# A change to a kernel

A Trainium2 kernel in raw Bass. Each change is traced through the code before it is run; then its result is given, and at the end why.

## The inputs

From the reference program:

~~~python
D_MODEL = 1024
BATCH = 1
SEQ = 512
DEPTH = 2
N_MIXERS = 2
N_SUB = 3
D_FF = 2816
MLSTM_HEADS = 8
MLSTM_DQK = D_MODEL // (2 * MLSTM_HEADS)
MLSTM_DV = D_MODEL // MLSTM_HEADS
MLSTM_CHUNK = 64
CONV_WIDTH = 4
MLSTM_QK_COLS = 2 * MLSTM_HEADS * MLSTM_DQK
MLSTM_V_COLS = MLSTM_HEADS * MLSTM_DV
MLSTM_PROJ = MLSTM_QK_COLS + 2 * MLSTM_V_COLS + 2 * MLSTM_HEADS
DIL_GROUPS = ((128, 1), (512, 4), (2048, 16))
N_GROUPS = len(DIL_GROUPS)
ATTN_HEADS = 8
ATTN_HEAD_DIM = D_MODEL // ATTN_HEADS
ATTN_PROJ = N_GROUPS * 3 * ATTN_HEADS * ATTN_HEAD_DIM
ALPHA = (2 * DEPTH) ** 0.25
BETA = (8 * DEPTH) ** -0.25
LN_EPS = 1e-5
RMS_EPS = 1e-6
N_MLSTM_LAYERS = (DEPTH + 1) // 2
N_ATTN_LAYERS = DEPTH // 2
kernel_name = 'hybrid_mlstm_dilated_attn_macaron_deepnorm_adaln'
_drawn_inputs = setup_inputs
def setup_inputs(seed: int = 0) -> dict:
    key = jax.random.key(seed)
    ks = jax.random.split(key, 20)
    na, nb_ = N_MLSTM_LAYERS, N_ATTN_LAYERS
    x = jax.random.normal(ks[0], (BATCH, SEQ, D_MODEL), jnp.float32)
    c = jax.random.normal(ks[1], (BATCH, D_MODEL), jnp.float32)
    ada_w = _dense(ks[2], D_MODEL, (DEPTH, D_MODEL, N_SUB * 3 * D_MODEL), 0.1)
    ada_b = 0.01 * jax.random.normal(ks[3], (DEPTH, N_SUB * 3 * D_MODEL), jnp.float32)
    ln_g = 1.0 + 0.02 * jax.random.normal(ks[4], (DEPTH, N_SUB, D_MODEL), jnp.float32)
    ln_b = 0.02 * jax.random.normal(ks[5], (DEPTH, N_SUB, D_MODEL), jnp.float32)
    ffn_w_in = _dense(ks[6], D_MODEL, (DEPTH, 2, D_MODEL, 2 * D_FF))
    ffn_w_out = _dense(ks[7], D_FF, (DEPTH, 2, D_FF, D_MODEL), BETA)
    mlstm_w_in = jnp.concatenate([
        _dense(ks[8], D_MODEL, (na, D_MODEL, MLSTM_QK_COLS)),
        _dense(ks[9], D_MODEL, (na, D_MODEL, MLSTM_V_COLS), BETA),
        _dense(ks[10], D_MODEL, (na, D_MODEL, MLSTM_V_COLS + 2 * MLSTM_HEADS)),
    ], axis=-1)
    mlstm_gate_bias = jnp.concatenate([
        0.1 * jax.random.normal(ks[11], (na, MLSTM_HEADS), jnp.float32),
        3.0 + 3.0 * jax.random.uniform(ks[12], (na, MLSTM_HEADS), jnp.float32),
    ], axis=-1)
    mlstm_conv_w = _dense(ks[13], CONV_WIDTH, (na, CONV_WIDTH, MLSTM_QK_COLS))
    mlstm_head_gain = 1.0 + 0.02 * jax.random.normal(ks[14], (na, MLSTM_V_COLS), jnp.float32)
    mlstm_w_out = _dense(ks[15], MLSTM_V_COLS, (na, MLSTM_V_COLS, D_MODEL), BETA)
    qkv_scale = jnp.array([1.0, 1.0, BETA], jnp.float32)[:, None]
    attn_w_in = (_dense(ks[16], D_MODEL, (nb_, D_MODEL, N_GROUPS, 3, ATTN_HEADS * ATTN_HEAD_DIM)) * qkv_scale
                 ).reshape(nb_, D_MODEL, ATTN_PROJ)
    attn_w_out = _dense(ks[17], ATTN_HEADS * ATTN_HEAD_DIM, (nb_, ATTN_HEADS * ATTN_HEAD_DIM, D_MODEL), BETA)
    return {'x': x, 'c': c, 'ada_w': ada_w, 'ada_b': ada_b, 'ln_g': ln_g, 'ln_b': ln_b,
            'ffn_w_in': ffn_w_in, 'ffn_w_out': ffn_w_out, 'mlstm_w_in': mlstm_w_in,
            'mlstm_gate_bias': mlstm_gate_bias, 'mlstm_conv_w': mlstm_conv_w,
            'mlstm_head_gain': mlstm_head_gain, 'mlstm_w_out': mlstm_w_out,
            'attn_w_in': attn_w_in, 'attn_w_out': attn_w_out}
def setup_inputs(seed=0):
    import zlib
    import numpy as np
    out = dict(_drawn_inputs(seed))
    spreads = {}
    factors = {'ada_b': 5.34, 'mlstm_head_gain': 8.0}
    for name, (base, spread) in spreads.items():
        noise = np.random.default_rng([zlib.crc32(name.encode()), seed]).standard_normal(out[name].shape)
        drawn = base * np.exp(spread * noise) if base else spread * noise
        out[name] = __import__('jax').numpy.asarray(drawn.astype(out[name].dtype))
    for name, factor in factors.items():
        out[name] = (out[name] * factor).astype(out[name].dtype)
    return out
~~~

## The kernel

This version passes the check below. Parts that the changes do not touch are left out, as marked.

~~~python
import math
from contextlib import ExitStack
import concourse.bass as bass
from concourse import mybir
F32 = mybir.dt.float32
F32R = mybir.dt.float32r
ALU = mybir.AluOpType
ACT = mybir.ActivationFunctionType
AX = mybir.AxisListType
P = 128
D_MODEL = 1024
SEQ = 512
D_FF = 2816
DEPTH = 2
N_SUB = 3
NLAYERS = DEPTH * N_SUB
HEADS = 8
DQK = 64
KD = D_MODEL // P
NF = D_FF // P
# ... lines 21 to 28 left out
DIL = 4
SCALE = P ** -0.5
MASKED = -1e30
RING = 4
ATT_RING = 3
K_CHUNKS = [(0, 8), (8, 8), (16, 6)]
FFN_UNITS = 2 * NF + len(K_CHUNKS) * KD
MLSTM_UNITS = 4 * KD
HEAD_UNITS = [(0, 0), (0, 1), (1, 0), (1, 1), (2, 0), (2, 1), (0, 2), (1, 2), (2, 2)]
ATT_HEAD_UNITS = len(HEAD_UNITS) * HEADS
FIRST = [0]
for _size in (FFN_UNITS, MLSTM_UNITS, FFN_UNITS, FFN_UNITS, ATT_HEAD_UNITS + KD, FFN_UNITS):
    FIRST.append(FIRST[-1] + _size)
N_UNITS = FIRST[-1]
ATT0, ATT1 = FIRST[4], FIRST[4] + ATT_HEAD_UNITS
# ... lines 44 to 49 stand in the diff
G1_COL, G2_COL = 7 * P, 11 * P
SEG = [0, 512, 896, 1152, 1280]
class Pos:
    def __init__(self, first, step=0, i=None):
        self.first, self.step, self.i = first, step, i
    def __add__(self, n):
        return Pos(self.first + n, self.step, self.i)
    def __sub__(self, n):
        return self + -n
    def __mul__(self, n):
        return Pos(self.first * n, self.step * n, self.i)
    def __floordiv__(self, n):
        assert self.step % n == 0
        return Pos(self.first // n, self.step // n, self.i)
    def __mod__(self, n):
        assert self.step % n == 0
        return self.first % n
    @property
    def at(self):
        return self.i * self.step + self.first if self.step else self.first
def at(first, step, i):
    return Pos(first, step, i) if i is not None else Pos(first)
def pos(x):
    return x if isinstance(x, Pos) else Pos(x)
def wait(eng, sem, count):
    count = pos(count)
    if count.step:
        assert count.first > 0, "a wait in a loop must be for a positive count"
    elif count.first <= 0:
        return
    eng.wait_ge(sem, count.at)
def one(index):
    return bass.ds(pos(index).at, 1)
def slot_of(u):
    u = pos(u)
    return (u - ATT0) % ATT_RING if ATT0 <= u.first < ATT1 else u % RING
def fill_of(u):
    u = pos(u)
    if u.first < ATT0:
        return u // RING + 1
    if u.first < ATT1:
        return (u - ATT0) // ATT_RING + (ATT0 // RING + 1)
    extra = ATT_HEAD_UNITS // ATT_RING if (u - ATT1) % RING < ATT_RING else 0
    return (u - ATT1) // RING + (ATT0 // RING + extra + 1)
def units_before(u):
    u = pos(u)
    if ATT0 + ATT_RING <= u.first < ATT1 + ATT_RING:
        return u - (ATT_RING - 1)
    if u.first == ATT1 + ATT_RING:
        return pos(0)
    return u - (RING - 1)
def trunk(nc, x, c, ada_w, ada_b, ln_g, ln_b, ffn_w_in, ffn_w_out, mlstm_w_in, mlstm_gate_bias,
          mlstm_conv_w, mlstm_head_gain, mlstm_w_out, attn_w_in, attn_w_out, out):
    stack = ExitStack()
    with stack:
        def keep(ctx, name, shape, dt=F32):
            return ctx.enter_context(nc.sbuf_tensor(name, shape, dt))
        def sb(name, shape, dt=F32):
            return keep(stack, name, shape, dt)
        def sem(name):
            return stack.enter_context(nc.semaphore(name))
        xres = sb("xres", [P, KD, SEQ])
        xh = sb("xh", [P, KD, SEQ], F32R)
        xl = sb("xl", [P, KD, SEQ], F32R)
        w_raw = sb("w_raw", [P, RING, KD, P])
        w_hi = sb("w_hi", [P, RING, KD, P], F32R)
        w_lo = sb("w_lo", [P, RING, KD, P], F32R)
        ada_t = sb("ada_t", [P, ADA_RING, CHUNK])
        ada_acc = sb("ada_acc", [P, CHUNK])
        ident = sb("ident", [P, P])
        ones = sb("ones", [P, P])
        cols = sb("cols", [P, 3, P])
        mod = sb("mod", [P, NLAYERS * 3 * KD])
        gate_c = sb("gate_c", [P, NLAYERS * KD])
        mul_c = sb("mul_c", [P, NLAYERS * KD])
        add_c = sb("add_c", [P, NLAYERS * KD])
        cond = sb("cond", [P, KD])
# ... lines 127 to 132 left out
        sq = sb("sq", [P, SEQ])
        st = sb("st", [P, 2, 5, 2])
        with ExitStack() as r:
            duo = keep(r, "duo", [P, 2, SEQ])
        acc = sb("acc", [P, 2, SEQ])
# ... lines 138 to 143 stand in the diff
        with ExitStack() as r:
            sig = keep(r, "sig", [P, HEADS, SEQ])
            qk = keep(r, "qk", [P, KD, SEQ])
            vtok = keep(r, "vtok", [P, NB, D_MODEL])
            with ExitStack() as rr:
# ... lines 149 to 182 left out
        ln_t = acc[:, :, 0:HALF]
        ln_m = ada_acc[:, :].rearrange("p (j q) -> p j q", q=HALF)
        psum = stack.enter_context(nc.psum_tensor("psum", [P, 8, SEQ], F32))
        def y_of(h):
            return yv[:, h, :] if h < 2 else qk[:, h // 2 - 1 + (HEADS // 2) * (h % 2), :]
# ... lines 188 to 199 stand in the diff
        s_sg, s_gu, s_hh, s_hl = sem("silu_gate"), sem("hidden"), sem("hidden_high"), sem("hidden_ready")
        s_z, s_sq, s_acc1, s_acc2 = sem("z_tiles"), sem("z_squares"), sem("z_sums"), sem("zz_sums")
        s_tail = sem("first_half_tiles")
        s_stat, s_mom, s_sd, s_rstd, s_bc = (sem("ln_sums"), sem("ln_moment_steps"), sem("ln_sd"),
                                             sem("ln_rstd"), sem("ln_rows_spread"))
# ... lines 205 to 229 left out
        s_fT, s_fo, s_fo2, s_out = (sem("out_transposed"), sem("out_by_act"), sem("out_by_dve"),
                                    sem("out_stored"))
        ffn_index = {0: 0, 2: 1, 3: 2, 5: 3}
        START = 2
        EV_START = 4
# ... lines 235 to 241 stand in the diff
            return 2 + 4 * n
        def tail(n):
            return 1 if n in ffn_index else 2
        def d0(n):
            return KD - tail(n)
# ... lines 247 to 258 left out
        def cols_of(half):
            return slice(half * HALF, (half + 1) * HALF)
        def tail_units(n):
            return 3 if n in ffn_index else 2
        def lead_limit(n):
            return ATT0 + ATT_RING if n == 3 else min(FIRST[n + 1] + RING, N_UNITS)
# ... lines 265 to 270 left out
        def unit_source(u):
            u = pos(u)
            n = max(k for k in range(NLAYERS) if FIRST[k] <= u.first)
            m = u - FIRST[n]
            if n in ffn_index:
                l, j = n // N_SUB, (n % N_SUB) // 2
                if m.first < 2 * NF:
                    col = (m // 2) * P + (m % 2) * D_FF
                    return w_in_v[l][j][:, :, bass.ds(col.at, P)]
                m = m - 2 * NF
                k0, kt = K_CHUNKS[m % 3]
                return w_out_v[l][j][:, k0:k0 + kt, bass.ds(((m // 3) * P).at, P)]
            if n == 1:
                part = m.first // KD
                col = (m - part * KD) * P + (0, V_COL, O_COL, 0)[part]
                return (ml_in_v, ml_in_v, ml_in_v, ml_out_v)[part][:, :, bass.ds(col.at, P)]
            if m.first >= ATT_HEAD_UNITS:
# ... lines 288 to 291 left out
        def ada_share(c0, d):
            if d == 0:
                return c0 + NF // 2, range(KD)
            return c0 + NF // 2 + 1 + (d - 1) // 3, (range(0, 3), range(3, 6), range(6, 8))[(d - 1) % 3]
        block = stack.enter_context(nc.Block())
        @block.sync
        def _(sp):
            def load_unit(u):
                wait(sp, s_lo, units_before(u))
                src = unit_source(u)
                sp.dma_start(w_raw[:, slot_of(u), 0:src.shape[1], :], src).then_inc(s_raw[slot_of(u)], 16)
            def load_ada(ch, ks=range(KD)):
# ... lines 304 to 326 stand in the diff
                    for j in range(4):
                        load_unit(Pos(u0 + 4 + j + start, step, i))
                    if with_ada:
                        load_ada(Pos(c0 + start // 4, step // 4, i))
                with_ada = ada_rounds(n) > 0
                r = min(ada_rounds(n) or NF, NF // 2 - 1)
                with sp.Fori(0, r) as i:
                    in_round(i, 0, 4)
                with_ada = ada_rounds(n) == NF // 2
                if r < NF // 2 - 1:
                    with sp.Fori(0, NF // 2 - 1 - r) as i:
                        in_round(i, 4 * r, 4)
                in_round(None, 4 * (NF // 2 - 1), 0)
                o0 = u0 + 2 * NF
                for d in range(KD):
# ... lines 342 to 344 left out
                    if n == 0 and d < d0(n):
                        load_ada(*ada_share(c0, d))
# ... lines 347 to 350 left out
            def attention():
# ... lines 352 to 354 left out
                with sp.Fori(0, HEADS - 1) as i:
# ... lines 356 to 365 left out
            for b in range(NB):
                sp.wait_ge(s_fo, b + 1)
                sp.wait_ge(s_fo2, b + 1)
                sp.dma_start(out[0, b * P:(b + 1) * P, :], xtok[:, b, :]).then_inc(s_out, 16)
            sp.wait_ge(s_out, 16 * NB)
        @block.gpsimd
        def _(pool):
            for w in range(2):
                nc.gpsimd.dma_start(gbias[:, w:w + 1], mlstm_gate_bias[0, w * HEADS:(w + 1) * HEADS].unsqueeze(1)
                                    ).then_inc(s_gb, 16)
            nc.gpsimd.memset(ident[:, :], 0.0).then_inc(s_const, 1)
            nc.gpsimd.memset(ones[:, :], 1.0).then_inc(s_const, 1)
# ... lines 378 to 380 left out
            nc.gpsimd.affine_select(out=ident[:, :], in_=ident[:, :], compare_op=ALU.not_equal, fill=1.0,
# ... lines 382 to 386 left out
            def z_sums(n):
                tiles = [(d, slice(0, SEQ), d) for d in range(d0(n))]
                for half in range(2):
                    tiles += [(d0(n) + i, cols_of(half), d0(n) + tail(n) * half + i) for i in range(tail(n) - 1)]
                for a, (d, c, k) in enumerate(tiles):
                    pool.wait_ge(s_z, z_before(n) + k + 1)
                    pool.wait_ge(s_acc1, acc_before(n) + a + 1)
                    nc.gpsimd.tensor_tensor(acc[:, 0, c], acc[:, 0, c], xres[:, d, c], ALU.add).then_inc(s_acc1, 1)
                    pool.wait_ge(s_sq, sq_before(n) + k + 1)
                    pool.wait_ge(s_acc2, acc_before(n) + a + 1)
                    nc.gpsimd.tensor_tensor(acc[:, 1, c], acc[:, 1, c], sq[:, c], ALU.add).then_inc(s_acc2, 1)
# ... lines 398 to 441 left out
        def _(act):
            def high(u):
# ... lines 444 to 446 left out
                nc.scalar.activation(w_hi[:, s], w_raw[:, s], ACT.Copy).then_inc(s_hi, 1)
            def square(n, d):
                wait(act, s_z, d + (z_before(n) + 1))
                wait(act, s_acc2, d + (acc_before(n) + 1))
                nc.scalar.activation(sq[:, :], xres[:, one(d), :], ACT.Square).then_inc(s_sq, 1)
# ... lines 452 to 461 left out
            def high_x(n, half, d, src):
                nc.scalar.activation(xh[:, d, cols_of(half)], src, ACT.Identity,
                                     bias=add_c[:, d + n * KD:d + n * KD + 1],
                                     scale=mul_c[:, d + n * KD:d + n * KD + 1]).then_inc(s_xhi, 1)
            def ln_tiles(n, half, ds):
                for d in ds:
                    src = ln_t[:, d % 2, :]
# ... lines 469 to 471 left out
                    nc.scalar.activation(xres[:, d, cols_of(half)], src, ACT.Identity,
                                         bias=cols[:, 0, 48 + n * KD + d:49 + n * KD + d],
                                         scale=cols[:, 0, n * KD + d:n * KD + d + 1]).then_inc(s_xnew, 1)
# ... lines 475 to 490 left out
            def ffn(n):
                u0, h0 = FIRST[n], NF * ffn_index[n]
                act.wait_ge(s_xnew, xnew_before(n))
                with act.Fori(0, NF // 2) as i:
                    for j in range(2):
# ... lines 496 to 502 left out
                        nc.scalar.activation(hh[:, one(f), :], duo[:, j:j + 1, :], ACT.Copy).then_inc(s_hh, 1)
# ... lines 504 to 512 left out
            def gates():
# ... lines 514 to 518 left out
                nc.scalar.activation(grow[:, 2, :], grow[:, 2, :], ACT.Ln, bias=ones[0:HEADS, 0:1]).then_inc(s_ga, 1)
                act.wait_ge(s_gr, 7)
                nc.scalar.activation(decay[:, SEG[NB]:], grow[:, 5, :], ACT.Exp, scale=-1.0).then_inc(s_ga, 1)
            def mlstm():
                n, u0, e0 = 1, FIRST[1], ev_before(1)
                act.wait_ge(s_xnew, xnew_before(n))
                act.wait_ge(s_gin, 32)
                nc.scalar.activation(g_hi[:, :, :], g_raw[:, :, :], ACT.Copy).then_inc(s_ghi, 1)
                for half in range(2):
                    for j in range(4):
# ... lines 529 to 531 left out
                        nc.scalar.activation(duo[:, j % 2, :], psum[:, j, :], ACT.Copy).then_inc(s_ev, 1)
# ... lines 533 to 537 left out
                with act.Fori(0, 2) as i:
                    for j in range(4):
# ... lines 540 to 542 left out
                        nc.scalar.activation(duo[:, j % 2, :], psum[:, j, :], ACT.Copy).then_inc(s_ev, 1)
                        high(m + (u0 + 4))
                def gate_out(h):
                    act.wait_ge(s_unit, u0 + 2 * KD + h + 1)
                    nc.scalar.activation(sig[:, h, :], psum[:, 6, :], ACT.Copy).then_inc(s_ev, 1)
# ... lines 548 to 583 left out
                for h in range(HEADS):
                    act.wait_ge(s_y2, h + 1)
                    nc.scalar.activation(xh[:, h, :], y_of(h), ACT.Copy).then_inc(s_yh, 1)
# ... lines 587 to 592 left out
            def attention():
                n, e0 = 4, ev_before(4)
                act.wait_ge(s_xnew, xnew_before(n))
                def head(t, prev):
                    for j in range(9):
# ... lines 598 to 600 left out
                        src = psum[:, j % 3, :]
                        if g:
                            src = src.rearrange("p (i r) -> p r i", r=DIL)
                        if which < 2:
                            if which == 0 and g == 0:
                                wait(act, s_as, t)
                            dst = (qT, kT)[which][:, g, :]
                        else:
                            wait(act, s_vt, t * 3 + (START + KD + g - 1))
                            dst = duo[:, g % 2, :]
                        if g:
                            dst = dst.rearrange("p (r i) -> p r i", r=DIL)
                        nc.scalar.activation(dst, src, ACT.Copy).then_inc(s_ev, 1)
# ... lines 614 to 644 left out
                def prob_out(t):
                    wait(act, s_pt, t + 1)
                    for bank in (3, 5):
                        b0 = (bank - 3) * 4
                        nc.scalar.activation(probT[:, b0:b0 + 4, :].rearrange("p b q -> p (b q)"),
                                             psum[:, bank, :], ACT.Copy).then_inc(s_pta, 1)
                def out_copy(t):
                    wait(act, s_o, t + 1)
                    nc.scalar.activation(yn[:, :], psum[:, 7, :], ACT.Copy).then_inc(s_on, 1)
                def out_high(t):
                    wait(act, s_oe, t + 1)
                    nc.scalar.activation(yh[:, one(t), :], yn[:, :].unsqueeze(1), ACT.Copy).then_inc(s_yh, 1)
# ... lines 657 to 662 left out
                token_exps(t)
                prob_out(t)
                out_copy(t)
                out_high(t)
                for d in range(d0(n)):
# ... lines 668 to 675 stand in the diff
            for half in range(2):
                for d in range(KD):
                    act.wait_ge(s_xnew, d + 1)
                    high_x(0, half, d, xres[:, d, cols_of(half)])
            ffn(0)
# ... lines 681 to 685 left out
            for b in range(NB):
                act.wait_ge(s_fT, 2 * b + 1)
                nc.scalar.activation(xtok[:, b, 0:SEQ], psum[:, 2 * b, :], ACT.Copy).then_inc(s_fo, 1)
        @block.vector
        def _(dve):
            def low(u):
                s = slot_of(u)
                wait(dve, s_hi, pos(u) + 1)
                nc.vector.tensor_tensor(w_lo[:, s], w_raw[:, s], w_hi[:, s].bitcast(F32),
                                        ALU.subtract).then_inc(s_lo, 1)
            def ada(ch, ks=range(KD)):
# ... lines 697 to 703 stand in the diff
                                                ALU.mult).then_inc(s_ada, 1)
                    else:
                        wait(dve, s_ada, ch * KD + k)
                        nc.vector.scalar_tensor_tensor(out=ada_acc[:, :], in0=ada_t[:, s, :],
                                                       scalar=cond[:, k:k + 1], in1=ada_acc[:, :],
                                                       op0=ALU.mult, op1=ALU.add).then_inc(s_ada, 1)
            def mod_column(ch):
                ch = pos(ch)
                l = ch.first // CHUNKS
                wait(dve, s_modp, ch + 1)
                nc.vector.tensor_tensor(mod[:, bass.ds((ch * 4).at, 4)], psum[:, 7, 0:4],
                                        cols[:, 1 + l, bass.ds(((ch - l * CHUNKS) * 4).at, 4)],
                                        ALU.add).then_inc(s_mod, 1)
            def derive(n, weight):
                c0, d0 = 3 * KD * n, der_before(n)
                wait(dve, s_mod, min((c0 + 5 * KD) // 4, 2 * CHUNKS))
                nc.vector.tensor_scalar(gate_c[:, n * KD:(n + 1) * KD], mod[:, c0 + 2 * KD:c0 + 3 * KD], 1.0,
                                        weight / ALPHA, ALU.add, ALU.mult).then_inc(s_der, 1)
# ... lines 722 to 724 left out
                nc.vector.scalar_tensor_tensor(out=mul_c[:, k1:k1 + KD], in0=mod[:, c1 + KD:c1 + 2 * KD],
                                               scalar=1.0, in1=cols[:, 0, n * KD:(n + 1) * KD],
                                               op0=ALU.add, op1=ALU.mult).then_inc(s_der, 1)
                nc.vector.scalar_tensor_tensor(out=add_c[:, k1:k1 + KD], in0=mod[:, c1 + KD:c1 + 2 * KD],
                                               scalar=1.0, in1=cols[:, 0, 48 + n * KD:48 + (n + 1) * KD],
                                               op0=ALU.add, op1=ALU.mult).then_inc(s_der, 1)
                dve.wait_ge(s_der, d0 + 3)
                nc.vector.tensor_tensor(add_c[:, k1:k1 + KD], add_c[:, k1:k1 + KD], mod[:, c1:c1 + KD],
                                        ALU.add).then_inc(s_der, 1)
            def clear_sums(n):
                dve.wait_ge(s_der, der_before(n) + 1)
                nc.vector.memset(acc[:, 0, :], 0.0).then_inc(s_acc1, 1)
                nc.vector.memset(acc[:, 1, :], 0.0).then_inc(s_acc2, 1)
            def z_tile(n, d, bank, unit):
                dve.wait_ge(s_unit, unit + 1)
                dve.wait_ge(s_xnew, xnew_before(n))
                nc.vector.scalar_tensor_tensor(out=xres[:, d, :], in0=psum[:, bank, :],
                                               scalar=gate_c[:, n * KD + d:n * KD + d + 1], in1=xres[:, d, :],
                                               op0=ALU.mult, op1=ALU.add).then_inc(s_z, 1)
            def z_tail(n, half, unit):
                c = cols_of(half)
                for i in range(tail(n)):
# ... lines 747 to 751 left out
                    nc.vector.scalar_tensor_tensor(out=xres[:, d, c], in0=psum[:, tail_bank(n, half, i), c],
                                                   scalar=gate_c[:, n * KD + d:n * KD + d + 1], in1=xres[:, d, c],
                                                   op0=ALU.mult, op1=ALU.add).then_inc(s_z, 1)
            def ln_moments(n, half):
                k = 3 * (2 * n + half)
                dve.wait_ge(s_stat, 2 * n + half + 1)
                nc.vector.tensor_scalar(st[:, half, 0, :], psum[:, 6 + half, 0:2], -1 / D_MODEL, None, ALU.mult
                                        ).then_inc(s_mom, 1)
                dve.wait_ge(s_mom, k + 1)
                nc.vector.tensor_tensor(st[:, half, 1, :], st[:, half, 0, :], st[:, half, 0, :], ALU.mult
                                        ).then_inc(s_mom, 1)
                dve.wait_ge(s_mom, k + 2)
                nc.vector.scalar_tensor_tensor(out=st[:, half, 2, :], in0=psum[:, 6 + half, 2:4], scalar=1 / D_MODEL,
                                               in1=st[:, half, 1, :], op0=ALU.mult, op1=ALU.subtract
# ... lines 766 to 769 left out
            def low_x(n, half, d, src):
                k = 2 * KD * n + KD * half + d + 1
                nc.vector.tensor_scalar(ln_m[:, d % 2, :], src, mul_c[:, d + n * KD:d + n * KD + 1],
                                        add_c[:, d + n * KD:d + n * KD + 1], ALU.mult, ALU.add).then_inc(s_xm, 1)
# ... lines 774 to 777 left out
            def ln_tiles(n, half, ds):
                k = 2 * KD * n + KD * half
                for a in ds[::2]:
                    for d in (a, a + 1):
                        if n + 1 < NLAYERS:
                            dve.wait_ge(s_xhi, 2 * KD + k + d - 1)
                        dve.wait_ge(s_xnew, KD + k + d - 1)
                        dve.wait_ge(s_bc, 2 * n + half + 1)
                        nc.vector.tensor_tensor(ln_t[:, d % 2, :], psum[:, 6 + half, 0:HALF], xres[:, d, cols_of(half)],
                                                ALU.add).then_inc(s_t, 1)
                    for d in (a, a + 1):
                        dve.wait_ge(s_t, k + d + 1)
                        nc.vector.tensor_tensor(ln_t[:, d % 2, :], ln_t[:, d % 2, :], psum[:, 6 + half, HALF:],
                                                ALU.mult).then_inc(s_tn, 1)
# ... lines 792 to 795 left out
            def layer_norm(n):
# ... lines 797 to 799 left out
                if n == 0:
                    mod_column(ada_chunks(n) + NF // 2 + 2)
                ln_moments(n, 0)
                if tail_units(n) == 3 and lead:
                    low(lead.pop(0))
                ln_inverse(n, 0)
                ln_tiles(n, 0, (0, 1))
                if lead:
                    low(lead.pop(0))
                z_tail(n, 1, last)
                ln_tiles(n, 0, (2, 3))
                if lead:
                    low(lead.pop(0))
# ... lines 813 to 816 left out
            def ffn(n):
                u0, h0, c0 = FIRST[n], NF * ffn_index[n], ada_chunks(n)
                dve.wait_ge(s_x, 2 * (n + 1) * KD)
                def in_round(i, start, with_ada):
                    for j in range(2):
# ... lines 822 to 825 left out
                        nc.vector.tensor_tensor(duo[:, j, :], duo[:, j, :], psum[:, 2 * j + 1, :],
                                                ALU.mult).then_inc(s_gu, 1)
                        low(u + 4)
# ... lines 829 to 860 left out
            def gates():
                steps = [0]
                def step(ins):
# ... lines 864 to 866 left out
                dve.wait_ge(s_gb, 32)
# ... lines 868 to 892 left out
            def mlstm():
# ... lines 894 to 898 left out
                for half in range(2):
                    for j in range(4):
# ... lines 901 to 904 left out
                        nc.vector.tensor_scalar(conv[:, s, :], duo[:, s, :], tap(3), None, ALU.mult).then_inc(s_cx, 1)
# ... lines 906 to 926 left out
                def weigh(h):
                    dve.wait_ge(s_S, h + 1)
                    dve.wait_ge(s_dm, 4 * (h + 1))
                    for bank, lo, hi in ((0, SEG[0], SEG[1]), (1, SEG[1], SEG[2]), (2, SEG[2], SEG[4])):
                        nc.vector.scalar_tensor_tensor(out=dmat[:, h % 2, lo:hi], in0=psum[:, bank, 0:hi - lo],
                                                       scalar=DQK ** -0.5, in1=dmat[:, h % 2, lo:hi],
                                                       op0=ALU.mult, op1=ALU.mult).then_inc(s_SD, 1)
# ... lines 934 to 937 left out
                for h in range(HEADS):
# ... lines 939 to 948 left out
                    nc.vector.scalar_tensor_tensor(out=den[:, s, :], in0=psum[:, 7, :], scalar=1 / P,
                                                   in1=den[:, s, :], op0=ALU.mult, op1=ALU.add).then_inc(s_tt, 1)
# ... lines 951 to 953 left out
                    nc.vector.tensor_tensor(y_of(h), psum[:, 3 + s, :], den[:, s, :], ALU.mult).then_inc(s_y1, 1)
                def gate(h):
                    dve.wait_ge(s_y1, h + 1)
                    dve.wait_ge(s_og, h + 1)
                    nc.vector.scalar_tensor_tensor(out=y_of(h), in0=y_of(h), scalar=cols[:, 0, 104 + h:105 + h],
                                                   in1=sig[:, h, :], op0=ALU.mult, op1=ALU.mult).then_inc(s_y2, 1)
# ... lines 960 to 973 left out
            def attention():
                n = 4
                dve.wait_ge(s_x, 2 * (n + 1) * KD)
                def head(t, prev):
                    for j in range(9):
                        m = t * 9 + j
                        low(m + (ATT0 + ATT_RING))
# ... lines 981 to 1004 left out
                def mask_scores(t):
                    wait(dve, s_as, t + 1)
                    own = lambda n_b: mask[:, 1:2, :].broadcast_to([P, n_b, P])
                    def masked(lo, n_b, bank, col, m):
                        nc.vector.tensor_tensor(prob[:, lo:lo + n_b, :],
                                                psum[:, bank, col * P:(col + n_b) * P].rearrange(
                                                    "p (b q) -> p b q", q=P), m, ALU.add).then_inc(s_am, 1)
# ... lines 1012 to 1024 left out
                    nc.vector.tensor_scalar(nb[:, :, :], mx[:, :, :], -SCALE, None, ALU.mult).then_inc(s_nb, 1)
                def class_stats(t):
# ... lines 1027 to 1033 left out
                    for g in range(2):
                        nc.vector.tensor_tensor(pd[:, g, :], pe12[:, g, :], dn[:, 1 + g, :], ALU.mult
                                                ).then_inc(s_pc, 1)
                    wait(dve, s_pc, t * 6 + 5)
                    nc.vector.tensor_tensor(pm[:, 1, :], pd[:, 0, :], pd[:, 1, :], ALU.add).then_inc(s_pc, 1)
                def token_stats(t):
# ... lines 1040 to 1045 left out
                    nc.vector.tensor_tensor(nd[:, 0, :], dn[:, 0, :], ne[:, 0, :], ALU.mult).then_inc(s_nc, 1)
                    nc.vector.tensor_tensor(nd[:, 1, :], nm[:, 1, :], ne[:, 1, :], ALU.mult).then_inc(s_nc, 1)
                    wait(dve, s_nc, t * 8 + 5)
                    nc.vector.tensor_tensor(nd[:, 0, :], nd[:, 0, :], nd[:, 1, :], ALU.add).then_inc(s_nc, 1)
# ... lines 1050 to 1052 left out
                    nc.vector.tensor_tensor(f12[:, :], ne[:, 1, :], nd[:, 1, :], ALU.mult).then_inc(s_nc, 1)
                    nc.vector.tensor_tensor(fac[:, 0, :], ne[:, 0, :], nd[:, 1, :], ALU.mult).then_inc(s_fac, 1)
                def scale_prob(t):
                    wait(dve, s_nld, t * 16 + 16)
                    for g in range(2):
                        nc.vector.tensor_tensor(fac[:, 1 + g, :], pe12[:, g, :], pf[:, :], ALU.mult
                                                ).then_inc(s_fac, 1)
                    wait(dve, s_fac, t * 3 + 3)
                    def scaled(blk, f, shape):
                        nc.vector.tensor_tensor(blk, blk, f.unsqueeze(2).broadcast_to(shape), ALU.mult
# ... lines 1063 to 1071 left out
                def out_join(t):
                    wait(dve, s_on, t + 1)
                    y = yn[:, :].rearrange("p (i r) -> p i r", r=DIL)
                    nc.vector.tensor_tensor(y, y, psum[:, 3, :].rearrange("p (r i) -> p i r", r=DIL), ALU.add
# ... lines 1076 to 1087 left out
                low(ATT1 + ATT_RING)
# ... lines 1089 to 1093 left out
                out_low(t)
                for d in range(d0(n)):
                    low(ATT1 + 4 + d)
                    z_tile(n, d, d, ATT1 + d)
                layer_norm(n)
            for k, (s, count) in enumerate(((s_z, START), (s_gu, START), (s_hl, START), (s_ev, EV_START), (s_cf, START),
# ... lines 1100 to 1108 stand in the diff
            dve.wait_ge(s_mask, 1)
            nc.vector.tensor_scalar(sel4[:, :], sel4[:, :], -MASKED, MASKED, ALU.mult, ALU.add).then_inc(s_mask, 1)
            dve.wait_ge(s_mask, 2)
            nc.vector.tensor_tensor(mask[:, 2, :].rearrange("p (a b) -> p a b", b=DIL),
# ... lines 1113 to 1131 stand in the diff
                if d >= 2 or half:
                    dve.wait_ge(s_x, KD * half + d - 1)
                low_x(0, half, d, xres[:, d, cols_of(half)])
            ffn(0)
            mlstm()
            ffn(2)
# ... lines 1138 to 1144 left out
        def _(pe):
            def products(u, k, out_ap, rh, rl, start, stop):
                s = slot_of(u)
                for w, r, first, last in ((w_hi, rh, True, False), (w_hi, rl, False, False), (w_lo, rh, False, True)):
                    mm = nc.tensor.matmul(out_ap, w[:, s, k, :], r, start=start and first, stop=stop and last)
# ... lines 1150 to 1156 left out
            def first_strips(n, count):
                for half in range(2):
                    c = cols_of(half)
                    for k in range(KD):
                        pe.wait_ge(s_x, 2 * KD * n + KD * half + k + 1)
                        for j in range(count):
                            joins = half == 0 and k == JOIN[j]
                            if half == 0 and k < JOIN[j]:
                                continue
# ... lines 1166 to 1177 left out
            def halves(n, first_unit, rh, rl):
                units = [(i, q) for i in range(tail(n)) for q in range(tail_units(n) // tail(n))]
                per = len(units) // tail(n)
                for half in range(2):
# ... lines 1182 to 1201 left out
                    if half == 0 and n == 0:
                        mod_sum(ada_chunks(n) + NF // 2 + 2)
            def mod_sum(ch):
                wait(pe, s_ada, pos(ch) * KD + KD)
                for j in range(4):
                    mm = nc.tensor.matmul(psum[:, 7, j:j + 1], ada_acc[:, j * P:(j + 1) * P], ones[:, 0:1],
                                          start=True, stop=True)
                mm.then_inc(s_modp, 1)
            def sums(n, half):
# ... lines 1211 to 1215 left out
                if half and ada_rounds(n):
                    pe.wait_ge(s_mod, ada_chunks(n + 1))
                for a, last in ((0, xres[:, KD - 1, :]), (1, sq)):
                    for b in range(2):
                        t = slice((2 * half + b) * P, (2 * half + b + 1) * P)
                        dst = psum[:, 6 + half, 2 * a + b:2 * a + b + 1]
                        nc.tensor.matmul(dst, acc[:, a, t], ones[:, 0:1], start=True, stop=False)
                        mm = nc.tensor.matmul(dst, last[:, t], ones[:, 0:1], start=False, stop=True)
                mm.then_inc(s_stat, 1)
            def spread(n, half):
                pe.wait_ge(s_rstd, 2 * n + half + 1)
                for a, q in enumerate((0, 4)):
                    for b in range(2):
                        mm = nc.tensor.matmul(psum[:, 6 + half, (2 * a + b) * P:(2 * a + b + 1) * P],
                                              st[:, half, q, b:b + 1].broadcast_to([P, P]), ident[:, :],
                                              start=True, stop=True)
                mm.then_inc(s_bc, 1)
            def ffn(n):
                u0, h0, c0 = FIRST[n], START + NF * ffn_index[n], ada_chunks(n)
                pe.wait_ge(s_gu, h0)
                first_strips(n, RING)
                def in_round(i, start, with_ada):
                    for j in range(2):
# ... lines 1239 to 1241 left out
                        if with_ada and j == 0:
                            mod_sum(Pos(c0 + start, 1, i))
                r = min(ada_rounds(n), NF // 2 - 1)
# ... lines 1245 to 1247 left out
                if r < NF // 2 - 1:
                    with pe.Fori(0, NF // 2 - 1 - r) as i:
                        in_round(i, r, False)
                for d in range(d0(n)):
                    pe.wait_ge(s_z, z_before(n) + d - 1)
                    for q, (k0, kt) in enumerate(K_CHUNKS):
                        if d == 0:
                            pe.wait_ge(s_hl, h0 + k0 + kt)
                        strip(u0 + 2 * NF + 3 * d + q, 4 + d % 2, kt, hh, hl, k0, q == 0, q == 2)
# ... lines 1257 to 1261 left out
            def mlstm():
# ... lines 1263 to 1315 left out
                for h in range(HEADS):
# ... lines 1317 to 1325 left out
                    for b in range(NB):
                        mm = nc.tensor.matmul(psum[:, 5, b * P:], ones[:, :], dmat[:, s, SEG[b]:SEG[b + 1]],
# ... lines 1328 to 1336 left out
                    nc.tensor.matmul(psum[:, 7, :], ones[:, :], nsq[:, :], start=True, stop=True).then_inc(s_ms, 1)
                gate_strip(HEADS - 1)
                pe.wait_ge(s_y1, HEADS)
                for k in range(HEADS):
                    pe.wait_ge(s_yr, k + 1)
                    for d in range(4):
                        start = 2 if d == 3 else 0
                        if k < start:
                            continue
# ... lines 1346 to 1355 left out
            def attention():
# ... lines 1357 to 1376 left out
                def turn(t, g):
# ... lines 1378 to 1381 left out
                    for b in range(NB):
                        mm = nc.tensor.transpose(psum[:, 7, b * P:(b + 1) * P], duo[:, g % 2, b * P:(b + 1) * P],
                                                 ident[:, :])
# ... lines 1385 to 1399 left out
                def prob_turn(t):
                    wait(pe, s_sc, t * 3 + 3)
                    for b in range(ATT_BLOCKS):
                        mm = nc.tensor.transpose(psum[:, 3 + b // 4, (b % 4) * P:(b % 4 + 1) * P], prob[:, b, :],
                                                 ident[:, :])
                    mm.then_inc(s_pt, 1)
                def values(t):
# ... lines 1407 to 1409 left out
                    for b in range(NB):
                        dst = psum[:, 7, b * P:(b + 1) * P]
                        if b:
                            nc.tensor.matmul(dst, vt[:, 0, b - 1, :], probT[:, 2 * b - 1, :], start=True, stop=False)
                        nc.tensor.matmul(dst, vt[:, 0, b, :], probT[:, 2 * b, :], start=(b == 0), stop=True)
                    for b in range(NB):
                        dst = psum[:, 3, b * P:(b + 1) * P]
                        nc.tensor.matmul(dst, vt[:, 1, b, :], probT[:, 7 + b, :], start=True, stop=False)
                        mm = nc.tensor.matmul(dst, vt[:, 2, b, :], probT[:, 11 + b, :], start=False, stop=True)
# ... lines 1419 to 1432 left out
                values(t)
                pe.wait_ge(s_yr, 2 * HEADS)
                for d in range(3):
                    products(ATT1 + d, HEADS - 1, psum[:, d, :], yh[:, HEADS - 1, :], yl[:, HEADS - 1, :],
                             False, True).then_inc(s_unit, 1)
                for d in range(3, d0(n)):
# ... lines 1439 to 1448 stand in the diff
                    pe.wait_ge(s_xnew, d - 3)
                for b in range(NB):
# ... lines 1451 to 1458 stand in the diff
            ffn(3)
            attention()
            ffn(5)
            sums(NLAYERS - 1, 1)
            spread(NLAYERS - 1, 1)
            for b in range(NB):
                pe.wait_ge(s_xnew, xnew_before(NLAYERS) - (KD if b < NB // 2 else 0))
                for d in range(KD):
                    mm = nc.tensor.transpose(psum[:, 2 * b + d // 4, (d % 4) * P:(d % 4 + 1) * P],
                                             xres[:, d, b * P:(b + 1) * P], ident[:, :])
# ... lines 1469 to 1471 left out
_INS = ['x', 'c', 'ada_w', 'ada_b', 'ln_g', 'ln_b', 'ffn_w_in', 'ffn_w_out', 'mlstm_w_in', 'mlstm_gate_bias',
        'mlstm_conv_w', 'mlstm_head_gain', 'mlstm_w_out', 'attn_w_in', 'attn_w_out']
# ... lines 1474 to 1488 left out
~~~

## The check

Each version is built for the chip and then run in the instruction-level simulator with its race detector on. The run must end, and the outputs must be finite and agree with the reference within bounds. A version can fail by a data race, a semaphore race, a deadlock, NaN or inf, wrong values, a read of memory that it has not written, or a refusal by the build. The simulator fills memory that was never written with NaN and refuses most reads of bytes that still belong to an earlier tile.

## Change 1, to the kernel above

~~~diff
--- before.py
+++ after.py
@@ -44,6 +44,7 @@
 CHUNK = 512
 CHUNKS = N_SUB * 3 * D_MODEL // CHUNK
 ADA_RING = 4
+UPFRONT = 4
 HALF = SEQ // 2
 JOIN = (0, 0, 1, 3)
 ATT_BLOCKS = 15
@@ -138,6 +139,7 @@
         with ExitStack() as r:
             xtok = keep(r, "xtok", [P, NB, D_MODEL])
             rows_t = keep(r, "rows_t", [P, 3, P])
+            ada_first = keep(r, "ada_first", [P, KD, UPFRONT * CHUNK])
         with ExitStack() as r:
             hh = keep(r, "hh", [P, NF, SEQ], F32R)
             hl = keep(r, "hl", [P, NF, SEQ], F32R)
@@ -188,12 +190,14 @@
         decay_d = nc.dram_tensor("decay_d", [HEADS, SEG[NB] + SEQ], F32, kind="Internal").ap()
         joint_d = nc.dram_tensor("joint_d", [2, SEQ], F32, kind="Internal").ap()
         share_d = nc.dram_tensor("share_d", [SEQ], F32, kind="Internal").ap()
-        s_rows, s_xtok, s_gb = sem("rows_in"), sem("xtok_in"), sem("gate_bias_in")
+        s_rows = [sem("first_rows_in"), sem("more_rows_in")]
+        s_xtok, s_gb = sem("xtok_in"), sem("gate_bias_in")
         s_const, s_mask, s_tok = sem("consts_made"), sem("mask_steps"), sem("start_values")
         s_colsT, s_cols, s_cond = sem("cols_transposed"), sem("cols_made"), sem("cond_made")
         s_xT = sem("x_transposed")
         s_raw = [sem(f"unit_in_slot{i}") for i in range(RING)]
         s_hi, s_lo, s_unit = sem("unit_high_made"), sem("unit_low_made"), sem("units_multiplied")
+        s_first = [sem(f"ada_first_in{k}") for k in range(KD)]
         s_ada_in = [sem(f"ada_in_slot{i}") for i in range(ADA_RING)]
         s_ada, s_modp, s_mod, s_der = sem("ada_macs"), sem("mod_summed"), sem("mod_made"), sem("derived")
         s_xnew, s_xhi, s_xm, s_x = sem("xres_tiles"), sem("x_high"), sem("x_modulated"), sem("x_ready")
@@ -235,7 +239,7 @@
         def ev_before(n):
             return EV_START + (0 if n == 1 else 3 * KD)
         def ada_chunks(n):
-            return {0: 4, 1: CHUNKS, 2: CHUNKS, 3: CHUNKS + NF // 2}.get(n, 2 * CHUNKS)
+            return {0: UPFRONT, 1: CHUNKS, 2: CHUNKS, 3: CHUNKS + NF // 2}.get(n, 2 * CHUNKS)
         def ada_rounds(n):
             return {0: NF // 2, 2: NF // 2, 3: CHUNKS - NF // 2}.get(n, 0)
         def der_before(n):
@@ -304,23 +308,27 @@
                 ch = pos(ch)
                 l = ch.first // CHUNKS
                 for k in ks:
-                    wait(sp, s_ada, ch * KD + (k - ADA_RING + 1))
+                    if ch.step or ch.first > UPFRONT or k >= ADA_RING:
+                        wait(sp, s_ada, ch * KD + (k - ADA_RING + 1))
                     src = ada_w[l, k * P:(k + 1) * P, bass.ds(((ch - l * CHUNKS) * CHUNK).at, CHUNK)]
                     sp.dma_start(ada_t[:, k % ADA_RING, :], src).then_inc(s_ada_in[k % ADA_RING], 16)
+            def load_first(k):
+                sp.dma_start(ada_first[:, k, :], ada_w[0, k * P:(k + 1) * P, 0:UPFRONT * CHUNK]).then_inc(s_first[k], 16)
             def rows(dst, src):
-                sp.dma_start(dst, src).then_inc(s_rows, 16)
+                sp.dma_start(dst, src).then_inc(s_rows[0], 16)
             rows(rows_t[0:48, 0, :], ln_g.rearrange("l s (t q) -> (l s t) q", q=P))
             rows(rows_t[48:96, 0, :], ln_b.rearrange("l s (t q) -> (l s t) q", q=P))
             rows(rows_t[96:104, 0, :], c.rearrange("b (t q) -> (b t) q", q=P))
             rows(rows_t[104:112, 0, :], mlstm_head_gain.rearrange("b (t q) -> (b t) q", q=P))
-            rows(rows_t[0:72, 1, :], ada_b[0].rearrange("(t q) -> t q", q=P))
-            rows(rows_t[72:104, 1, :], mlstm_conv_w[0].rearrange("j (t q) -> (j t) q", q=P))
-            rows(rows_t[0:72, 2, :], ada_b[1].rearrange("(t q) -> t q", q=P))
+            for k in range(4):
+                load_first(k)
             sp.dma_start(xtok[:, :, :], x[0].rearrange("(b p) d -> p b d", p=P)).then_inc(s_xtok, 16)
-            for ch in range(4):
-                load_ada(ch)
+            for k in (4, 5):
+                load_first(k)
             for u in range(RING):
                 load_unit(u)
+            for k in (6, 7):
+                load_first(k)
             def ffn(n):
                 u0, c0 = FIRST[n], ada_chunks(n)
                 def in_round(i, start, step):
@@ -668,8 +676,16 @@
                     high(ATT1 + 4 + d)
                     square(n, d)
                 layer_norm(n)
+            def rows(dst, src):
+                act.dma_start(dst, src).then_inc(s_rows[1], 16)
+            rows(rows_t[0:72, 1, :], ada_b[0].rearrange("(t q) -> t q", q=P))
+            rows(rows_t[72:104, 1, :], mlstm_conv_w[0].rearrange("j (t q) -> (j t) q", q=P))
+            rows(rows_t[0:72, 2, :], ada_b[1].rearrange("(t q) -> t q", q=P))
             act.wait_ge(s_cols, 1)
             nc.scalar.activation(cond[:, :], cols[:, 0, 96:104], ACT.Silu).then_inc(s_cond, 1)
+            for d in range(KD):
+                act.wait_ge(s_xT, d + 1)
+                nc.scalar.activation(xres[:, d, :], psum[:, d % 4, :], ACT.Copy).then_inc(s_xnew, 1)
             for u in range(RING):
                 high(u)
             act.wait_ge(s_der, 2)
@@ -697,7 +713,7 @@
                 ch = pos(ch)
                 for k in ks:
                     s = k % ADA_RING
-                    wait(dve, s_ada_in[s], ch * 32 + 16 * (k // ADA_RING + 1))
+                    wait(dve, s_ada_in[s], (ch - UPFRONT) * 32 + 16 * (k // ADA_RING + 1))
                     if k == 0:
                         wait(dve, s_modp, ch)
                         nc.vector.tensor_scalar(ada_acc[:, :], ada_t[:, s, :], cond[:, 0:1], None,
@@ -1100,9 +1116,10 @@
                              (s_vt, START), (s_vc, START), (s_qk, START))):
                 nc.vector.memset(token[:, k:k + 1], 0.0).then_inc(s, count)
             dve.wait_ge(s_colsT, 1)
-            nc.vector.tensor_copy(cols[:, 0, 0:112], psum[:, 4, 0:112]).then_inc(s_tok, 1)
-            nc.vector.tensor_copy(cols[:, 1, 0:104], psum[:, 4, P:P + 104]).then_inc(s_tok, 1)
-            nc.vector.tensor_copy(cols[:, 2, 0:72], psum[:, 4, 2 * P:2 * P + 72]).then_inc(s_cols, 1)
+            nc.vector.tensor_copy(cols[:, 0, 0:112], psum[:, 4, 0:112]).then_inc(s_cols, 1)
+            dve.wait_ge(s_colsT, 3)
+            nc.vector.tensor_copy(cols[:, 1, 0:104], psum[:, 5, 0:104]).then_inc(s_cols, 1)
+            nc.vector.tensor_copy(cols[:, 2, 0:72], psum[:, 6, 0:72]).then_inc(s_cols, 1)
             dve.wait_ge(s_const, 7)
             nc.vector.tensor_reduce(sel4[:, :], ident[:, :].rearrange("p (a b) -> p b a", b=DIL), AX.X, ALU.add
                                     ).then_inc(s_mask, 1)
@@ -1113,19 +1130,28 @@
                                     mask[:, 1, :].rearrange("p (a b) -> p a b", b=DIL),
                                     sel4[:, :].unsqueeze(1).broadcast_to([P, P // DIL, DIL]), ALU.add
                                     ).then_inc(s_mask, 1)
-            for d in range(KD):
-                dve.wait_ge(s_xT, d + 1)
-                nc.vector.tensor_copy(xres[:, d, :], psum[:, d % 4, :]).then_inc(s_xnew, 1)
             dve.wait_ge(s_cond, 1)
-            for u in range(RING):
-                if u == 0:
-                    for ch in range(4):
-                        ada(ch)
-                        mod_column(ch)
-                    dve.wait_ge(s_mod, 4)
-                    nc.vector.tensor_scalar(mul_c[:, 0:KD], mod[:, KD:2 * KD], 1.0, None, ALU.add).then_inc(s_der, 1)
-                    nc.vector.tensor_copy(add_c[:, 0:KD], mod[:, 0:KD]).then_inc(s_der, 1)
-                low(u)
+            total = ada_first[:, 0, :]
+            for k in range(KD):
+                if k == 6:
+                    for u in range(RING):
+                        low(u)
+                dve.wait_ge(s_first[k], 16)
+                if k == 0:
+                    nc.vector.tensor_scalar(total, total, cond[:, 0:1], None, ALU.mult).then_inc(s_ada, UPFRONT)
+                    continue
+                dve.wait_ge(s_ada, UPFRONT * k)
+                for a in range(2 if k == KD - 1 else 1):
+                    c = slice(0, UPFRONT * CHUNK) if k < KD - 1 else slice(a * KD * P, (a + 1) * KD * P)
+                    nc.vector.scalar_tensor_tensor(out=total[:, c], in0=ada_first[:, k, c], scalar=cond[:, k:k + 1],
+                                                   in1=total[:, c], op0=ALU.mult, op1=ALU.add
+                                                   ).then_inc(s_ada, UPFRONT if k < KD - 1 else UPFRONT // 2)
+            dve.wait_ge(s_modp, UPFRONT)
+            nc.vector.tensor_tensor(mod[:, 0:2 * KD], psum[:, 7, 0:2 * KD], cols[:, 1, 0:2 * KD], ALU.add
+                                    ).then_inc(s_mod, UPFRONT)
+            dve.wait_ge(s_mod, UPFRONT)
+            nc.vector.tensor_scalar(mul_c[:, 0:KD], mod[:, KD:2 * KD], 1.0, None, ALU.add).then_inc(s_der, 1)
+            nc.vector.tensor_copy(add_c[:, 0:KD], mod[:, 0:KD]).then_inc(s_der, 1)
             dve.wait_ge(s_der, 2)
             for half, d in [(h, d) for h in range(2) for d in range(KD)]:
                 dve.wait_ge(s_xnew, d + 1)
@@ -1439,10 +1465,12 @@
                     strip(ATT1 + d, d, KD, yh, yl)
                 halves(n, ATT1 + d0(n), yh, yl)
             pe.wait_ge(s_const, 5)
-            pe.wait_ge(s_rows, 16 * 7)
+            pe.wait_ge(s_rows[0], 16 * 4)
             for a, rows in enumerate((112, 104, 72)):
-                mm = nc.tensor.transpose(psum[:, 4, a * P:a * P + rows], rows_t[0:rows, a, :], ident[0:rows, 0:rows])
-            mm.then_inc(s_colsT, 1)
+                if a == 1:
+                    pe.wait_ge(s_rows[1], 16 * 3)
+                nc.tensor.transpose(psum[:, 4 + a, 0:rows], rows_t[0:rows, a, :], ident[0:rows, 0:rows]
+                                    ).then_inc(s_colsT, 1)
             pe.wait_ge(s_xtok, 16)
             for d in range(KD):
                 if d >= 4:
@@ -1451,8 +1479,12 @@
                     mm = nc.tensor.transpose(psum[:, d % 4, b * P:(b + 1) * P], xtok[:, b, d * P:(d + 1) * P],
                                              ident[:, :])
                 mm.then_inc(s_xT, 1)
-            for ch in range(4):
-                mod_sum(ch)
+            for j in range(2 * KD):
+                if j % KD == 0:
+                    pe.wait_ge(s_ada, UPFRONT * KD - (UPFRONT // 2 if j == 0 else 0))
+                mm = nc.tensor.matmul(psum[:, 7, j:j + 1], ada_first[:, 0, j * P:(j + 1) * P], ones[:, 0:1],
+                                      start=True, stop=True)
+            mm.then_inc(s_modp, UPFRONT)
             ffn(0)
             mlstm()
             ffn(2)
~~~

### Trace

1. Hunks in order.
   - `UPFRONT = 4` is a new constant.
   - `ada_first` [P, 8, 2048] joins `xtok` and `rows_t` in the scope that `hh`/`hl` follow.
   - `s_rows` becomes a list of two, and `s_first` adds eight semaphores.
   - `ada_chunks` is the same in value.
   - SP: `load_ada` gets a conditional wait, `load_first` is new, and three row loads leave.
   - ACT: three row DMAs, and the eight `xres` copies from banks 0 to 3.
   - DVE `ada`: the `s_ada_in` count is shifted by `UPFRONT`.
   - DVE: `cols` copies from banks 4, 5, 6 counted by `s_cols`.
   - DVE: `ada_first` sums, one `mod` add, and `low(u)` at k == 6.
   - PE: three transposes, each incrementing `s_colsT`, and sixteen `mod` matmuls.

2. Space. `xtok` takes 16384 bytes, `rows_t` 1536 and `ada_first` 8·2048·4 = 65536, together 83456. `hh` and `hl` take 2·22·512·4 = 90112 in the same place after that scope closes. The peak does not grow through this scope.

3. Does something live at the start sit under `ada_first`? `mask`, `sel4`, `gbias` and `token` are written early, but their allocations are left out. `mask` and `gbias` must outlive `ffn(0)`, which fills all of `hh` and `hl`; 83456 < 90112, so neither can lie in the new range. `token` and `sel4` remain unseen.

4. Does a `hh` write in `ffn(0)` overtake readers of `ada_first`, `xtok` or `rows_t`? ACT writes `hh` from `duo` after a DVE product, which needs PE units. PE issues those after the transposes and `mod` matmuls. Explicitly, the last matmul increments `s_modp`, DVE waits for it, then come `s_mod`, `s_der` and `s_x`. Every DMA into these buffers was waited on by DVE (`s_first[k]` ≥ 16) or PE (`s_rows`, `s_xtok`). The alias is ordered.

5. Rows. SP issues four loads on `s_rows[0]` and PE waits 64. ACT issues three on `s_rows[1]` and PE waits 48 before a = 1. Both waits are for full totals; the Trainium skill page "DMA: Bandwidth & Descriptors" warns that a lower count can be filled by another DMA in flight on the same semaphore. Rows 0..111, 0..103 and 0..71 are fully written. ACT is a legal HWDGE issuer, and its DMAs precede its first wait.

6. Banks at the column copies. DVE reads bank 4 at `s_colsT` ≥ 1 while PE may write banks 5 and 6. The collision rule on the PSUM page concerns one bank and quadrant, and these differ. Banks 5 and 6 are read after count 3. Later PE use of 4 to 6 follows its wait for `s_ada` ≥ 30, and those DVE increments come after the copies.

7. Does the `mod` add read `cols[:, 1]` too early? `s_cond` formerly covered the third copy; now ACT starts `cond` at `s_cols` ≥ 1, which covers only `cols[:, 0]`. The Vector page says a same-engine read-after-write is unsafe without a semaphore. After the copies DVE issues the `tensor_reduce`, then `dve.wait_ge(s_mask, 1)` and `(s_mask, 2)`, both met by later DVE instructions in a FIFO queue. The `s_ada` and `s_modp` waits follow too. The copies are complete before the add.

8. `xres` on ACT. PE fills bank d%4, for d ≥ 4 after `s_xnew` ≥ d-3: d = 4 waits 1 (bank 0 copied), d = 7 waits 4 (bank 3). ACT waits `s_xT` ≥ d+1.

9. Could `ffn(0)` put strips in banks 0 to 3 before ACT has read them? The first strip waits for `s_x` 1, and `low_x` of d = 0 waits only `s_xnew` ≥ 1. But DVE ran `low(0)`..`low(3)` before, waiting `s_hi` 1..4, and ACT issues `high(u)` after all eight copies. So d = 7's bank read is finished by then.

10. Sums on DVE.
   - k = 0 adds 4 to `s_ada`. k = 1 waits 4, k = 3 waits 12, k = 6 waits 24 and leaves 28.
   - k = 7 waits 28 and writes columns 0:1024 (30), then 1024:2048 (32).
   - Inputs all start at partition 0 and shapes agree at 2048 or 1024. All operands are fp32.

11. PE `mod` matmuls. j = 0 waits 32-2 = 30 and reads columns 0..1023 through j = 7. j = 8 waits 32 and reads the other half. While 30 holds, DVE writes only the upper half. Each bank 7 column is a one-matmul group, so bits cleared by the next `start=True` lose no sum. `mod[:, 0:16]` equals four chunks of four columns, and `cols[:, 1, 0:16]` holds the same `ada_b[0]` rows. `s_modp` becomes 4, then `s_mod` 4.

12. Handover to chunk 4. In the SP loop `ch` is Pos(4, 1, i), so the wait stays.
   - i = 0, k = 0: 29, met by 30. k = 3: 32. k = 4: 33, which is chunk 4's first MAC, freeing slot 0.
   - i = 1, k = 0: 37, the MAC of chunk 4, k = 4.
   - Last loop trip i = 9, chunk 13, k = 0: 101 = 32 + 9·8 - 3.
   - The slots start empty, so the early waits guard nothing. All increments come from DVE alone, so none is ambiguous.

13. `s_ada_in`: chunk 4, k = 0 waits (4-4)·32+16 = 16, a positive count. k = 4 waits 32. Chunk 5, k = 0 waits 48. Each slot gets two DMAs a chunk, so the count is exact. `ada` at k = 0 waits `s_modp` ≥ 4, now true at once. `mod_sum(4)` waits `s_ada` 40, after the DVE read of bank 7.

14. Deadlock? SP's opening loads have no positive wait: `units_before(3)` is 0. DVE needs `s_cond`, which ACT gives after `s_cols` 1. DVE at k == 6 needs `high`, which needs the ACT copies, which need PE transposes; those need rows, `xtok` and `s_xnew`. PE reaches the `s_ada` wait only after the transposes. No cycle is formed.

15. `s_tok` now gets no increment. No printed line waits on it, though left-out lines could. DVE's new local `c` shadows the input, but the printed DVE helpers define their own or do not use it. Nine more semaphores are small against the 256 on the core, of which some are reserved, though the full total cannot be formed.

16. Weighing. No printed place yields a fault. The riskiest new access is the `mod` add's read of `cols[:, 1]`, closed by `dve.wait_ge(s_mask, 2)`. Next is bank reuse after the ACT copies, closed by `wait(dve, s_hi, pos(u) + 1)`. What remains are left-out users of `s_tok` and the placement of `token` and `sel4`. The forecast is that the version passes.

Verdict before the run: it passes the check (chance of passing: 85 in 100).

### Result

The version passed the check.

## Why change 1 passed

A near version failed with a semaphore race:

~~~text
SemaphoreRace: DVE (I-3128) waits for semaphore $117 ada_first_in >= 16, which can be met by SP (I-52) (incremented it to 16) and also by SP (I-64) (incremented it to 128): on hardware the wait may pass after either.
~~~

From that version to this one (the hunks that bear on the fault; one other is left out):

~~~diff
--- before.py
+++ after.py
@@ -191,5 +191,6 @@
         joint_d = nc.dram_tensor("joint_d", [2, SEQ], F32, kind="Internal").ap()
         share_d = nc.dram_tensor("share_d", [SEQ], F32, kind="Internal").ap()
-        s_rows, s_xtok, s_gb = sem("rows_in"), sem("xtok_in"), sem("gate_bias_in")
+        s_rows = [sem("first_rows_in"), sem("more_rows_in")]
+        s_xtok, s_gb = sem("xtok_in"), sem("gate_bias_in")
         s_const, s_mask, s_tok = sem("consts_made"), sem("mask_steps"), sem("start_values")
         s_colsT, s_cols, s_cond = sem("cols_transposed"), sem("cols_made"), sem("cond_made")
@@ -197,5 +198,5 @@
         s_raw = [sem(f"unit_in_slot{i}") for i in range(RING)]
         s_hi, s_lo, s_unit = sem("unit_high_made"), sem("unit_low_made"), sem("units_multiplied")
-        s_first = sem("ada_first_in")
+        s_first = [sem(f"ada_first_in{k}") for k in range(KD)]
         s_ada_in = [sem(f"ada_in_slot{i}") for i in range(ADA_RING)]
         s_ada, s_modp, s_mod, s_der = sem("ada_macs"), sem("mod_summed"), sem("mod_made"), sem("derived")
@@ -313,5 +314,11 @@
                     sp.dma_start(ada_t[:, k % ADA_RING, :], src).then_inc(s_ada_in[k % ADA_RING], 16)
             def load_first(k):
-                sp.dma_start(ada_first[:, k, :], ada_w[0, k * P:(k + 1) * P, 0:UPFRONT * CHUNK]).then_inc(s_first, 16)
+                sp.dma_start(ada_first[:, k, :], ada_w[0, k * P:(k + 1) * P, 0:UPFRONT * CHUNK]).then_inc(s_first[k], 16)
+            def rows(dst, src):
+                sp.dma_start(dst, src).then_inc(s_rows[0], 16)
+            rows(rows_t[0:48, 0, :], ln_g.rearrange("l s (t q) -> (l s t) q", q=P))
+            rows(rows_t[48:96, 0, :], ln_b.rearrange("l s (t q) -> (l s t) q", q=P))
+            rows(rows_t[96:104, 0, :], c.rearrange("b (t q) -> (b t) q", q=P))
+            rows(rows_t[104:112, 0, :], mlstm_head_gain.rearrange("b (t q) -> (b t) q", q=P))
             for k in range(4):
                 load_first(k)
@@ -671,9 +678,5 @@
                 layer_norm(n)
             def rows(dst, src):
-                act.dma_start(dst, src).then_inc(s_rows, 16)
-            rows(rows_t[0:48, 0, :], ln_g.rearrange("l s (t q) -> (l s t) q", q=P))
-            rows(rows_t[48:96, 0, :], ln_b.rearrange("l s (t q) -> (l s t) q", q=P))
-            rows(rows_t[96:104, 0, :], c.rearrange("b (t q) -> (b t) q", q=P))
-            rows(rows_t[104:112, 0, :], mlstm_head_gain.rearrange("b (t q) -> (b t) q", q=P))
+                act.dma_start(dst, src).then_inc(s_rows[1], 16)
             rows(rows_t[0:72, 1, :], ada_b[0].rearrange("(t q) -> t q", q=P))
             rows(rows_t[72:104, 1, :], mlstm_conv_w[0].rearrange("j (t q) -> (j t) q", q=P))
@@ -1133,11 +1137,14 @@
                     for u in range(RING):
                         low(u)
-                dve.wait_ge(s_first, 16 * (k + 1))
+                dve.wait_ge(s_first[k], 16)
                 if k == 0:
                     nc.vector.tensor_scalar(total, total, cond[:, 0:1], None, ALU.mult).then_inc(s_ada, UPFRONT)
-                else:
-                    dve.wait_ge(s_ada, UPFRONT * k)
-                    nc.vector.scalar_tensor_tensor(out=total, in0=ada_first[:, k, :], scalar=cond[:, k:k + 1],
-                                                   in1=total, op0=ALU.mult, op1=ALU.add).then_inc(s_ada, UPFRONT)
+                    continue
+                dve.wait_ge(s_ada, UPFRONT * k)
+                for a in range(2 if k == KD - 1 else 1):
+                    c = slice(0, UPFRONT * CHUNK) if k < KD - 1 else slice(a * KD * P, (a + 1) * KD * P)
+                    nc.vector.scalar_tensor_tensor(out=total[:, c], in0=ada_first[:, k, c], scalar=cond[:, k:k + 1],
+                                                   in1=total[:, c], op0=ALU.mult, op1=ALU.add
+                                                   ).then_inc(s_ada, UPFRONT if k < KD - 1 else UPFRONT // 2)
             dve.wait_ge(s_modp, UPFRONT)
             nc.vector.tensor_tensor(mod[:, 0:2 * KD], psum[:, 7, 0:2 * KD], cols[:, 1, 0:2 * KD], ALU.add
@@ -1459,8 +1466,10 @@
                 halves(n, ATT1 + d0(n), yh, yl)
             pe.wait_ge(s_const, 5)
-            pe.wait_ge(s_rows, 16 * 7)
+            pe.wait_ge(s_rows[0], 16 * 4)
             for a, rows in enumerate((112, 104, 72)):
-                mm = nc.tensor.transpose(psum[:, 4, a * P:a * P + rows], rows_t[0:rows, a, :], ident[0:rows, 0:rows])
-            mm.then_inc(s_colsT, 1)
+                if a == 1:
+                    pe.wait_ge(s_rows[1], 16 * 3)
+                nc.tensor.transpose(psum[:, 4 + a, 0:rows], rows_t[0:rows, a, :], ident[0:rows, 0:rows]
+                                    ).then_inc(s_colsT, 1)
             pe.wait_ge(s_xtok, 16)
             for d in range(KD):
@@ -1471,6 +1480,7 @@
                                              ident[:, :])
                 mm.then_inc(s_xT, 1)
-            pe.wait_ge(s_ada, UPFRONT * KD)
             for j in range(2 * KD):
+                if j % KD == 0:
+                    pe.wait_ge(s_ada, UPFRONT * KD - (UPFRONT // 2 if j == 0 else 0))
                 mm = nc.tensor.matmul(psum[:, 7, j:j + 1], ada_first[:, 0, j * P:(j + 1) * P], ones[:, 0:1],
                                       start=True, stop=True)
~~~

The place most exposed is the set of eight `load_first(k)` loads. SP issues them with no wait between them, and DVE consumes them one by one. Here each load has its own semaphore, `s_first = [sem(f"ada_first_in{k}") for k in range(KD)]`, and DVE waits `dve.wait_ge(s_first[k], 16)`. That is the full count of the only DMA that increments it.

The near version used one `s_first`, with `then_inc(s_first, 16)` in every load and `dve.wait_ge(s_first, 16 * (k + 1))`. Its message names the DVE wait for 16, which SP (I-52) meets by reaching 16 and SP (I-64) by reaching 128. 8·16 = 128, so all eight loads were counted together. The deciding rule is stated by the message, and the Trainium skill's page "DMA: Bandwidth & Descriptors" gives the same ground: a DMA's engines finish independently, so a later DMA's completions can fill an earlier one's count.

A shared semaphore is sound where the wait is for the sum of everything issued, as with `pe.wait_ge(s_rows[0], 16 * 4)` and `pe.wait_ge(s_rows[1], 16 * 3)`.

The halved `s_ada` step also holds. The count of 30 comes after columns 0:1024, which are all that j = 0 to 7 read.

On a chip. No chip run of this version is shown, and a pass in the simulator leaves that open.

The trace in hindsight. The outcome was reached, but the deciding point got little care. Step 4 mentions `s_first[k]` ≥ 16 in passing, and step 5 applies the sharing rule to the row loads alone. No step asks whether the eight overlapping loads may be told apart. Step 16 ranks the `cols[:, 1]` read as riskiest instead.

Step 9 says "`low_x` of d = 0 waits only `s_xnew` ≥ 1". `dve.wait_ge(s_der, 2)` also stands before that loop, and the slip changes nothing.

Steps 3 and 15 left `token`, `sel4` and unseen users of `s_tok` open. The pass settles these for the simulator only.

To carry over. When a change issues several DMAs without waits between them and a consumer takes them one at a time, check that each load has its own semaphore. A shared count is safe only when each increment that the wait does not count is ordered after the wait or after the increments that it counts; a wait for the total of all of them leaves no such increment.
